# A change to a kernel

A Trainium2 kernel in raw Bass. Each change is traced through the code before it is run; then its result is given, and at the end why.

## The inputs

From the reference program:

~~~python
D_MODEL = 1024
BATCH = 1
SEQ = 256
DEPTH = 1
CHUNK = 64
N_ATTN_HEADS = 8
HEAD_DIM = 64
D_ATTN = N_ATTN_HEADS * HEAD_DIM
D_LRU = D_MODEL - D_ATTN
N_LRU_BLOCKS = 8
LRU_BLOCK = D_LRU // N_LRU_BLOCKS
CONV_WIDTH = 4
LRU_C = 8.0
N_IDX_HEADS = 8
IDX_DIM = 64
TOPK_MAX = 256
Q_BLOCK = 128
NUM_BUCKETS = 32
MAX_DISTANCE = 128
D_FF = 2816
N_MOD = 9
EPS = 1e-6
SPLIT_SIZES = (D_ATTN, D_ATTN, D_ATTN, N_IDX_HEADS * IDX_DIM, IDX_DIM, N_IDX_HEADS, D_LRU, D_LRU)
D_IN = sum(SPLIT_SIZES)
DEPTH_2 = 2
GRID_W = 64
CTX_LEN = 256
N_MIXERS = 3
ROPE_THETA = 10000.0
NEG_INF = -1e30
MLA_V = 64
MLA_HEADS = D_MODEL // MLA_V
MLA_NOPE = 64
MLA_ROPE = 32
MLA_QK = MLA_NOPE + MLA_ROPE
MLA_Q_LORA = 12 * MLA_V
MLA_KV_LORA = 4 * MLA_V
DIFF_HD = 64
DIFF_HEADS = D_MODEL // (2 * DIFF_HD)
DIFF_WIDTH = DIFF_HEADS * 2 * DIFF_HD
SWA_HD = 64
SWA_HEADS = D_MODEL // SWA_HD
SWA_KV_HEADS = 4
SWA_GROUP = SWA_HEADS // SWA_KV_HEADS
WINDOW = 128
PEER_HEADS = 8
PEER_KEYS = 128
def setup_inputs(seed=0):
    out = dict(first_inputs(seed))
    for name, value in second_inputs(seed + 1).items():
        if name != "x":
            out[name + "_2"] = value
    return out
def setup_inputs(seed=0):
    import zlib
    import numpy as np
    out = dict(_drawn_inputs(seed))
    spreads = {}
    factors = {'lru_conv_b': 3.784,
     'lru_b_a': 8.0,
     'lru_b_i': 8.0,
     'ffn2_post_g': 3.282,
     'norm_mix_2': 8.0,
     'norm_ffn_2': 4.815,
     'mla_g_cq_2': 8.0,
     'mla_g_ckv_2': 8.0,
     'mla_g_q_2': 8.0,
     'mla_g_k_2': 8.0,
     'diff_g_q_2': 8.0,
     'diff_g_k_2': 8.0,
     'diff_g_sub_2': 8.0}
    for name, (base, spread) in spreads.items():
        noise = np.random.default_rng([zlib.crc32(name.encode()), seed]).standard_normal(out[name].shape)
        drawn = base * np.exp(spread * noise) if base else spread * noise
        out[name] = jnp.asarray(drawn.astype(out[name].dtype))
    for name, factor in factors.items():
        out[name] = (out[name] * factor).astype(out[name].dtype)
    return out
~~~

## The kernel

This version passes the check below. Parts that the changes do not touch are left out, as marked.

~~~python
from contextlib import ExitStack
import itertools
import numpy as np
import concourse.bass as bass
from concourse import mybir
F32 = mybir.dt.float32
F32R = mybir.dt.float32r
U32 = mybir.dt.uint32
I32 = mybir.dt.int32
ALU = mybir.AluOpType
ACT = mybir.ActivationFunctionType
AX = mybir.AxisListType
P = 128
D = 1024
DT = D // P
SEQ = 256
# ... lines 17 to 22 left out
HD = 64
TOPK = 64
CHUNK = 64
MLA_HEADS = 16
MLA_NOPE = 64
MLA_ROPE = 32
MLA_QK = MLA_NOPE + MLA_ROPE
DIFF_HEADS = 8
PEER_HEADS = 8
# ... lines 32 to 37 left out
RING = 4
# ... lines 39 to 44 left out
CHUNKS = [
# ... lines 46 to 61 left out
N_RING = N_CHUNKS - SKIPPED
# ... lines 63 to 76 left out
    at, out = 0, {}
# ... lines 78 to 81 left out
COL_AT, N_COLS = _offsets(COLS)
ROW_AT, N_ROWS = _offsets(ROWS)
class Signal:
    def __init__(self, sem, base):
        self.sem, self.base = sem, base
    def at(self, n):
        return n + self.base
# ... lines 89 to 95 left out
class Core:
# ... lines 97 to 133 left out
        self.ps = ctx.enter_context(nc.psum_tensor("ps", [P, 8, 512], F32))
# ... lines 135 to 155 left out
    def col(self, name, i=0, n=None):
        at, width = COL_AT[name]
        n = width - i if n is None else n
        return self.cols[:, at + i:at + i + n]
    def row(self, name):
        at, width = ROW_AT[name]
# ... lines 162 to 177 left out
def each_chunk(eng, n, body, peel=RING):
# ... lines 179 to 182 left out
    done = peel
# ... lines 184 to 197 left out
    def __init__(self, k, g, n, at, bufs=2):
        self.k, self.g, self.n, self.bufs = k, g, n, bufs
        self.ahead = 0
# ... lines 201 to 256 left out
        self.following, following.ahead = following, n
    def tiles_to(self, following):
        following.w.ahead, following.ready = EARLY, self
# ... lines 260 to 264 left out
    def vector(self, dve):
        pass
# ... lines 267 to 292 left out
    def vector(self, dve):
        k = self.k
        dve.wait_ge(self.cond_high.sem, self.cond_high.at(1))
        dve.tensor_tensor(k.cs_parts[:, :, 0, 1], k.cs[:, 0:DT], k.cs_parts[:, :, 0, 0].bitcast(F32), ALU.subtract)\
           .then_inc(self.cond_low.sem, 1)
        self.following.early_lows(dve)
        dve.wait_ge(self.load.sem, self.load.at(16))
        dve.tensor_reduce(k.pair_sum[:], k.ident[:, 0:4].rearrange("p (j two) -> p j two", two=2), AX.X, ALU.add)\
           .then_inc(self.pair.sem, 1)
        self.lam.sums_of(dve)
        self.finish(dve)
# ... lines 304 to 309 left out
class Modulation(Stage):
# ... lines 311 to 337 left out
        def turn(j):
            pe.wait_ge(self.copied.sem, self.copied.at(j + 1))
            if j == 0:
                pe.wait_ge(pair.sem, pair.at(1))
            if j >= 2:
                pe.wait_ge(self.added.sem, self.added.at(j - 1))
            for q in range(4):
                mm = pe.matmul(k.ps[:, 2 + j % 2, q:q + 1], self.row[0:2, j % 2, q * P:(q + 1) * P],
                               k.pair_sum[0:2, 0:1], start=True, stop=True)
            mm.then_inc(self.turned.sem, 1)
# ... lines 348 to 360 left out
    def vector(self, dve):
        k, w = self.k, self.w
        k.enter(dve, self.s)
        bias = k.col("b_ada")
        def add(j):
            dve.wait_ge(self.turned.sem, self.turned.at(j + 1))
            dve.tensor_tensor(k.mod1[:, 4 * j:4 * j + 4], k.ps[:, 2 + j % 2, 0:4], bias[:, 4 * j:4 * j + 4], ALU.add)\
               .then_inc(self.added.sem, 1)
        for c in range(MOD_HEAD):
            w.low(dve, c + 4, c + 4)
            if c % 2 and c >= 3:
                add(c // 2 - 1)
        add(MOD_HEAD // 2 - 1)
        self.setup.lam.difference(dve)
        dve.wait_ge(self.added.sem, self.added.at(self.rows_done))
        dve.wait_ge(k.x_load.sem, k.x_load.at(16))
        dve.wait_ge(k.ones_ready.sem, k.ones_ready.at(1))
        dve.scalar_tensor_tensor(k.coef[:, 0, 0, :], k.mod1[:, DT:2 * DT], 1.0, k.col("ffn1_pre"), ALU.add, ALU.mult)\
           .then_inc(k.stage_done, 1)
class SideModulation:
# ... lines 381 to 444 left out
        self.done = 0
# ... lines 446 to 449 left out
    def gains(self, dve, blocks=(), layer=None):
        k = self.k
        kinds = (("ffn1_pre", "ffn1_post", 0.5), ("mix_pre", "mix_post", 1.0), ("ffn2_pre", "ffn2_post", 0.5))
        for b, which in blocks:
# ... lines 454 to 460 left out
        if layer is not None:
# ... lines 462 to 467 left out
class SideTurn:
    def __init__(self, side, g, ms, bank, blocks=(), layer=None, column=0):
        self.side, self.g, self.bank, self.blocks, self.layer = side, g, bank, blocks, layer
# ... lines 471 to 475 left out
    def tensor(self, pe):
        side, k = self.side, self.side.k
        for n, i in enumerate(self.which):
            pe.wait_ge(side.steps.sem, side.steps.at(side.totals[self.g][i][3]))
            total = side.sums[self.g][i]
            for q in range(DT):
                tile = total[:, q * P:(q + 1) * P] if len(total.shape) == 2 else total[:, q // 2, q % 2 * P:(q % 2 + 1) * P]
                at = self.column + n * DT + q
                mm = pe.matmul(k.ps[:, self.bank, at:at + 1], tile, k.ones[:, 0:1], start=True, stop=True)
        mm.then_inc(self.turned.sem, 1)
    def vector(self, dve):
        side, k = self.side, self.side.k
        dve.wait_ge(self.turned.sem, self.turned.at(1))
        for n, i in enumerate(self.which):
            layer, m, cond, _ = side.totals[self.g][i]
            at = slice(m * DT, (m + 1) * DT)
            if layer is None:
                out, bias = k.mod1[:, at], k.col("b_ada", m * DT, DT)
            else:
                out, bias = k.mod2[:, layer, at, cond - 1], k.col("b_ada2", N_MOD2 * layer + m * DT, DT)
            turned = k.ps[:, self.bank, self.column + n * DT:self.column + (n + 1) * DT]
            last = dve.tensor_tensor(out, turned, bias, ALU.add)
        last.then_inc(self.added.sem, 1)
        dve.wait_ge(self.added.sem, self.added.at(1))
        side.gains(dve, self.blocks, self.layer)
        dve.memset(k.small[:, 8:16], 0.0).then_inc(self.gained.sem, 1)
        dve.wait_ge(self.gained.sem, self.gained.at(1))
def mean_root(k, act, sums_ready, T, width, root_ready, region=None):
    act.wait_ge(sums_ready.sem, sums_ready.at(1))
    act.activation(k.root[:, 0:T], k.ps[:, 0, 0:T], ACT.Sqrt, bias=k.eps[:, 0:1],
                   scale=1.0 / width).then_inc(root_ready.sem, 1)
class Norm(Stage):
    source = None
    split_before = False
    def __init__(self, k, parts, high=None, before=None, after=None, sq=None, late=None):
        self.late = late
        self.sq = k.hT if sq is None else sq
        self.k, self.s, self.parts, self.high, self.before, self.after = k, k.stage(), parts, high, before, after
        self.highs = k.count_of("norm_highs", DT * len(parts)) if high is not None else None
# ... lines 515 to 526 left out
    def scalar(self, act):
# ... lines 528 to 535 left out
        for turn in (self.before, self.late):
# ... lines 537 to 539 left out
        for t in range(DT):
            for lo, hi, _, shift in self.parts:
                n += 1
                act.wait_ge(self.scaled.sem, self.scaled.at(n))
                out = k.hT if self.high is None else self.high
                last = act.activation(out[:, t, lo:hi], k.hT[:, t, lo:hi], ACT.Identity, bias=shift[:, t:t + 1])
                if self.high is not None:
# ... lines 547 to 555 left out
        for turn in (self.late, self.after):
            if turn:
                turn.tensor(pe)
    def vector(self, dve):
        k = self.k
        k.enter(dve, self.s)
        T = self.hi - self.lo
# ... lines 563 to 580 left out
        for t in range(DT):
# ... lines 582 to 585 left out
            if t and self.high is not None:
                low(t - 1)
        if self.high is not None:
# ... lines 589 to 591 left out
class PostNorm(Stage):
    ahead = source = None
    def __init__(self, k, gain, at, before, after=None):
        self.k, self.s, self.gain, self.before, self.after = k, k.stage(), gain, before, after
# ... lines 596 to 608 left out
    def scalar(self, act):
# ... lines 610 to 613 left out
        if self.ahead:
            self.ahead.high(act, 0, 0, early=True)
        mean_root(k, act, self.sums, SEQ, D, self.root)
        if self.ahead:
            self.ahead.high(act, 1, 1, early=True)
# ... lines 619 to 628 left out
    def vector(self, dve):
        k = self.k
        k.enter(dve, self.s)
        if self.before:
            self.before.vector(dve)
        if self.ahead:
            self.ahead.low(dve, 0, 0, early=True)
        dve.wait_ge(self.root.sem, self.root.at(1))
        dve.reciprocal(k.rstd[:, 0:SEQ], k.root[:, 0:SEQ]).then_inc(self.inverse.sem, 1)
        dve.wait_ge(self.inverse.sem, self.inverse.at(1))
        def add(t):
            dve.wait_ge(self.scaled.sem, self.scaled.at(t + 1))
            dve.tensor_tensor(k.xT[:, t, 0:SEQ], k.xT[:, t, 0:SEQ], self.sq[:, t, :], ALU.add)\
               .then_inc(self.x_ready.sem if t < DT - 1 else k.stage_done, 1)
        for t in range(DT):
            dve.scalar_tensor_tensor(self.sq[:, t, :], self.y[:, t, :], self.gain[:, t:t + 1], k.rstd[:, 0:SEQ],
                                     ALU.mult, ALU.mult).then_inc(self.scaled.sem, 1)
            if t:
                add(t - 1)
        add(DT - 1)
class FeedForward(Stage):
    BANKS = (0, 1, 6, 7)
    def __init__(self, k, name, h, side, group):
        self.k, self.s, self.h, self.side, self.group = k, k.stage(), h, side, group
        self.w = SplitWeights(k, FIRST[name + "_up"], FT + FT // 2, 0)
        self.act = k.split_room(8192 + 2048, 2, FT, SEQ)
        at = 10240 + 2 * FT * SEQ
# ... lines 656 to 663 left out
    def tensor(self, pe):
        k, w = self.k, self.w
        early_products(pe, self.ready, w, self.h,
                       lambda f, j: k.ps[:, self.BANKS[f], j * SEQ:(j + 1) * SEQ], shared=True)
        def up(f, r, i):
# ... lines 669 to 673 left out
            for j in range(2):
                n = 0
                for t in range(DT):
                    for a, b in PARTS:
                        mm = pe.matmul(k.ps[:, self.BANKS[r % 4], j * SEQ:(j + 1) * SEQ], w.tile(r, a, j * DT + t),
# ... lines 679 to 681 left out
        def down(c, r, i):
            w.wait(pe, c + FT)
            for j in range(2):
                pe.wait_ge(self.low.sem, c * 2 + self.low.at(j + 1))
                for t in range(DT):
                    for a, b in PARTS:
                        mm = pe.matmul(k.ps[:, 2 + t // 2, (t % 2) * SEQ:(t % 2 + 1) * SEQ], w.tile(r + FT, a, j * DT + t),
                                       self.act[:, b, one(c * 2 + j), :].rearrange("p a t -> p (a t)"),
                                       start=first(c, 1) and j == 0 and t % 2 == 0 and a == b, stop=True,
                                       skip_group_check=True)
# ... lines 692 to 694 left out
    def scalar(self, act):
# ... lines 696 to 701 left out
        def up(f, r, i):
# ... lines 703 to 706 left out
            act.activation(self.silu[:, r % 2, :], k.ps[:, self.BANKS[r % 4], 0:SEQ], ACT.Silu).then_inc(self.silu_ready.sem, 1)
# ... lines 708 to 714 left out
    def vector(self, dve):
# ... lines 716 to 724 left out
        def up(f, r, i):
# ... lines 726 to 730 left out
            dve.tensor_tensor(self.raw[:, r % 2, :], self.silu[:, r % 2, :],
                              k.ps[:, self.BANKS[r % 4], SEQ:2 * SEQ], ALU.mult).then_inc(self.hidden.sem, 1)
# ... lines 733 to 748 left out
class Projections(Stage):
    ORDER = (7, 8, 6, 4, 5, 9, 10, 0, 1, 2, 3)
    CHUNKS = len(ORDER)
# ... lines 752 to 790 left out
    def scalar(self, act):
        k, w = self.k, self.w
        k.enter(act, self.s)
        act.dma_start(k.mix.bias, k.io["rel_table"]).then_inc(k.bias_ready.sem, 16)
# ... lines 795 to 842 left out
class MixRoom:
    def __init__(self, k):
# ... lines 845 to 848 left out
        self.bias = k.room(18944, 2, HEADS1, SEQ)
        self.xl, self.ki, self.wi, self.qi, self.gl, self.q, self.kk = 0, 4, 5, 6, 10, 14, 18
class Recurrence:
    def __init__(self, k):
        self.k = k
        m, at = k.mix, 23040
# ... lines 855 to 914 left out
    def sigmoids(self, act, g):
# ... lines 916 to 918 left out
        out, bias = self.t["ri"[g]], ("b_a", "b_i")[g]
        for c in range(4):
            last = act.activation(out[:, c, :], k.ps[:, 4 + 2 * g + c // 2, (c % 2) * SEQ:(c % 2 + 1) * SEQ], ACT.Sigmoid,
                                  bias=k.col(bias, c, 1))
# ... lines 923 to 938 left out
    def vector(self, dve, step):
        t, chain = self.t, self.chain
        if step == 0:
            dve.wait_ge(self.acts.sem, self.acts.at(4))
            chain(dve.tensor_tensor(t["sq"], t["a"], t["a"], ALU.mult))
        elif step == 1:
            dve.scalar_tensor_tensor(t["b"], t["sq"], 1.0, t["b"], ALU.add, ALU.mult).then_inc(self.steps.sem, 1)
        elif step == 6:
            dve.wait_ge(self.acts.sem, self.acts.at(5))
            chain(dve.tensor_tensor(t["b"], t["b"], t["i"], ALU.mult))
        elif 7 <= step < 11:
            c = step - 7
            ins = dve.tensor_tensor_scan(t["h"][:, c, :], t["a"][:, c, :], t["b"][:, c, :], 0.0, ALU.mult, ALU.add)
            if c == 3:
                chain(ins)
        elif step == 11:
            dve.tensor_tensor(t["h"], t["h"], t["gelu"], ALU.mult).then_inc(self.steps.sem, 1)
# ... lines 956 to 969 left out
    def roots(self, act):
        k = self.k
        act.wait_ge(self.sums.sem, self.sums.at(1))
        act.activation(k.root[:, 0:SEQ], k.ps[:, 7, 0:SEQ], ACT.Sqrt, bias=k.eps[:, 0:1],
# ... lines 974 to 981 left out
class Indexer:
    def __init__(self, k):
        self.k = k
        at = 6656
# ... lines 986 to 990 left out
        self.scores = k.count_of("index_scores", 16)
# ... lines 992 to 996 left out
    def turn(self, pe):
        k, m = self.k, self.k.mix
        for q in range(2):
            mm = pe.transpose(k.ps[:, 2, q * 8:q * 8 + 8], m.proj[0:8, m.wi, q * P:(q + 1) * P], k.ident[0:8, 0:8])
        mm.then_inc(self.turned.sem, 1)
    def products(self, pe, group):
        k, m = self.k, self.k.mix
        for u in range(4 * group, 4 * group + 4):
# ... lines 1005 to 1008 left out
            pe.matmul(k.ps[:, 4 + u % 4, 0:SEQ], m.proj[half, m.qi + h // 2, q * P:(q + 1) * P], m.proj[half, m.ki, :],
                      start=True, stop=True).then_inc(self.scores.sem, 1)
    def relus_of(self, act, group):
        k = self.k
        for u in range(4 * group, 4 * group + 4):
            act.wait_ge(self.scores.sem, self.scores.at(u + 1))
# ... lines 1015 to 1047 left out
    def mask(self, dve):
# ... lines 1049 to 1052 left out
        for q in range(2):
            dve.tensor_tensor(m.bias[:, q, :, :], m.bias[:, q, :, :],
                              self.score[:, q, :].unsqueeze(1).to_broadcast([P, HEADS1, SEQ]), ALU.add)
class Unit:
    def __init__(self, q, keys, values, out, bias=None, weight=None, head=None, scale=None):
        self.scale = scale
        self.q, self.keys, self.values, self.out = q, keys, values, out
        self.bias, self.weight, self.head = bias, weight, head
        self.n = 128 * len(values)
        self.width = values[0].shape[-1]
class Attention(Stage):
    def __init__(self, k, units, at, scale=None, turn=None, turned=None, beside=None, side=None, paired=False):
        self.paired = paired
        self.beside, self.side = beside, side
        self.k, self.s, self.units, self.scale, self.turn, self.buf = k, k.stage(), units, scale, turn, turned
        n, heads = len(units), len(turn or ())
        self.probs = k.room(at, 2, 512)
        self.probsT = k.room(at + 1024, 2, 512)
        self.logits = k.room(at + 3584, 3, SEQ) if units[0].bias is not None else None
# ... lines 1072 to 1074 left out
        self.scores = k.count_of("attn_scores", n)
        self.max = k.count_of("attn_max", n)
        self.exps = k.count_of("attn_exps", n)
        self.turns = k.count_of("attn_probs_turned", n)
        self.copies = k.count_of("attn_probs_copied", n)
        self.values = k.count_of("attn_values", n)
        self.outs = k.count_of("attn_outs", n)
        self.dve_chain = k.count_of("attn_dve_chain", n + sum(u.bias is not None for u in units)
                                  + sum(u.weight is not None for u in units)
# ... lines 1084 to 1093 stand in the diff
            pe.wait_ge(self.head_copied.sem, self.head_copied.at(2 * h + j))
        d = self.turn[h][j][0].shape[-1]
        for t, src in enumerate(self.turn[h][j]):
            mm = pe.transpose(k.ps[0:d, 7, t * P:(t + 1) * P], src, k.ident)
        mm.then_inc(self.head_turned.sem, 1)
    def copy_head(self, act, h, j):
        k = self.k
        if h >= 2:
            act.wait_ge(self.scores.sem, self.scores.at(self.first_of[h - 1]))
        act.wait_ge(self.head_turned.sem, self.head_turned.at(2 * h + j + 1))
        d = self.turn[h][j][0].shape[-1]
        w = P * len(self.turn[h][j])
        act.activation(self.buf[0:d, h % 2, j, 0:w], k.ps[0:d, 7, 0:w], ACT.Copy).then_inc(self.head_copied.sem, 1)
    def next_head(self, u):
        x = self.units[u]
        j = u - self.first_of[x.head] if self.turn else 2
        return [(x.head + 1, j)] if j < 2 and x.head + 1 < len(self.turn) else []
    def tensor(self, pe):
        k, units = self.k, self.units
        self.source.wait_bank(pe)
        if self.side:
            self.side.tensor(pe)
        k.enter(pe, self.s)
        def score(u, n):
            last = units[u + n - 1]
# ... lines 1119 to 1130 stand in the diff
            if u >= 2:
                pe.wait_ge(self.copies.sem, self.copies.at(u - 1))
            for j in range(x.n // P):
                mm = pe.transpose(k.ps[:, 2 + u % 2, j * P:(j + 1) * P], self.probs[:, u % 2, j * P:(j + 1) * P], k.ident)
            mm.then_inc(self.turns.sem, 1)
# ... lines 1136 to 1143 stand in the diff
            mm.then_inc(self.values.sem, 1)
        if self.turn:
            self.turn_head(pe, 0, 0)
            self.turn_head(pe, 0, 1)
        n = len(units)
        for step in range(-3, n):
            if step + 3 < n:
                for h, j in self.next_head(step + 3):
                    self.turn_head(pe, h, j)
                if not self.paired:
# ... lines 1154 to 1158 left out
            if step >= 0:
                value(step)
        if self.beside:
            self.beside.tensor(pe)
    def scalar(self, act):
        k = self.k
        k.enter(act, self.s)
# ... lines 1166 to 1184 stand in the diff
        k, units = self.k, self.units
        k.enter(dve, self.s)
        chain = Chain(dve, self.dve_chain)
        if self.side and self.turn:
            self.side.vector(dve)
        def row_max(u):
            x = units[u]
# ... lines 1192 to 1198 stand in the diff
            nmax = self.nmax[:, u % 3:u % 3 + 1]
            ins = dve.tensor_reduce(nmax, src, AX.X, ALU.max, negate=True)
            if x.scale is not None:
                chain(ins)
                ins = dve.tensor_tensor(nmax, nmax, x.scale, ALU.mult)
            ins.then_inc(self.max.sem, 1)
        def copy(u):
            x = units[u]
            dve.wait_ge(self.turns.sem, self.turns.at(u + 1))
            if u >= 2:
                dve.wait_ge(self.values.sem, self.values.at(u - 1))
            dve.tensor_copy(self.probsT[:, u % 2, 0:x.n], k.ps[:, 2 + u % 2, 0:x.n]).then_inc(self.copies.sem, 1)
        def out(u):
            x = units[u]
            share = self.share[:, u % 2:u % 2 + 1]
            chain(dve.reciprocal(share, self.total[:, u % 4:u % 4 + 1]))
            dve.wait_ge(self.values.sem, self.values.at(u + 1))
            result = self.result(u)
            if x.weight is None:
                ins = dve.tensor_scalar(x.out, result, share, None, ALU.mult)
            else:
                chain(dve.tensor_tensor(share, share, x.weight, ALU.mult))
                dve.wait_ge(self.outs.sem, self.outs.at(u))
                ins = dve.scalar_tensor_tensor(x.out, result, share, x.out, ALU.mult, ALU.add)
            ins.then_inc(self.outs.sem, 1)
        n = len(units)
# ... lines 1225 to 1238 stand in the diff
    m = k.mix
    units = []
    m.attn = k.room(m.scratch + 2560, 2, 512)
    for pair, q, odd in itertools.product(range(HEADS1 // 2), range(2), range(2)):
            h, half = 2 * pair + odd, slice(64 * odd, 64 * odd + 64)
            units.append(Unit(m.proj[half, m.q + h // 2, q * P:(q + 1) * P], m.proj[half, m.kk + h // 2, :],
                              [m.v[:, j, h * HD:(h + 1) * HD] for j in range(2)],
                              m.attn[:, q, h * HD:(h + 1) * HD], bias=m.bias[:, q, h, :]))
    return Attention(k, units, m.scratch, scale=HD ** -0.5, beside=lru, side=side, paired=True)
class TurnNormed(Stage):
# ... lines 1249 to 1256 left out
    def scalar(self, act):
# ... lines 1258 to 1263 left out
        act.activation(self.root, self.ms, ACT.Sqrt, bias=k.eps[:, 0:1], scale=1.0 / 512).then_inc(self.squares.sem, 1)
# ... lines 1265 to 1269 left out
    def vector(self, dve):
        k, m = self.k, self.k.mix
        k.enter(dve, self.s)
        dve.wait_ge(self.squares.sem, self.squares.at(3))
        dve.reciprocal(self.inv, self.root).then_inc(self.scaled.sem, 1)
        dve.wait_ge(self.scaled.sem, self.scaled.at(1))
        for q in range(2):
            dve.tensor_scalar(m.attn[:, q, :], m.attn[:, q, :], self.inv[:, q:q + 1], None,
                              ALU.mult).then_inc(self.scaled.sem, 1)
        self.lru.out(dve)
        self.finish(dve, (self.moved, 1))
# ... lines 1281 to 1303 left out
    def vector(self, dve):
        k = self.k
        k.enter(dve, self.s)
        dve.wait_ge(k.chunk_products, self.g + 4)
        dve.memset(k.small[:, 0:8], 0.0).then_inc(k.stage_done, 1)
# ... lines 1309 to 1317 left out
class TokenProduct(Stage):
    def __init__(self, k, name, n_k, tiles, lhs, out, at=None, norm=None, steps={}, norm_rows={}, chain=None):
# ... lines 1320 to 1323 left out
        self.w = SplitWeights(k, self.g, self.chunks, at) if at is not None else None
# ... lines 1325 to 1335 left out
        for at, (n, t) in enumerate(quads):
# ... lines 1337 to 1355 left out
    def copies(self, eng, odd, split, step):
        k, done = self.k, 0
        for n, tiles in enumerate(self.tiles):
            last = ((n + 1) * self.n_k - 1) // 4
            if self.w:
                while done < min(last + 2, self.chunks):
                    split(done)
                    step(done)
                    done += 1
# ... lines 1365 to 1368 left out
            for tile in tiles:
                if tile % 2 == odd:
                    out = self.out(n, tile)
                    src = self.k.ps[:, 4 * (n % 2) + tile, :]
                    if len(out.shape) == 3:
                        src = src.rearrange("p (h d) -> p h d", d=out.shape[-1])
                    yield out, src
    def scalar(self, act):
# ... lines 1377 to 1386 left out
        for out, src in self.copies(act, 0, lambda c: self.w.high(act, c, c), step):
            act.activation(out, src, ACT.Copy).then_inc(self.act_copied.sem, 1)
    def vector(self, dve):
        self.k.enter(dve, self.s)
        chain = Chain(dve, self.chain) if self.norm else None
        def step(c):
            for name, j in self.steps.get(c, ((), ()))[1]:
                if name == "prepare":
                    self.norm.prepare(dve, chain)
                elif name == "sums":
                    self.norm.sums(dve, chain, j)
                elif name == "scale":
                    self.norm.scale(dve, chain, j)
                else:
                    self.norm.rotate(dve, chain, j)
        for out, src in self.copies(dve, 1, lambda c: self.w.low(dve, c, c), step):
            dve.tensor_copy(out, src).then_inc(self.dve_copied.sem, 1)
        self.finish(dve, (self.act_copied, self.even[-1]), (self.dve_copied, self.odd[-1]))
# ... lines 1405 to 1407 left out
        self.k, self.s, self.g, self.side = k, k.stage(), FIRST["mla_down"], side
# ... lines 1409 to 1456 left out
    def vector(self, dve):
        self.k.enter(dve, self.s)
        self.side.begin(dve, self.side.MLA_LATER)
        self.side.run(self.side.total // 3)
        self.gate.vector(dve)
        self.side.run(self.side.total)
        self.finish(dve, (self.copied, 5))
# ... lines 1464 to 1466 left out
class LatentNorm(Stage):
# ... lines 1468 to 1484 left out
    def scalar(self, act):
        k = self.k
        for j, (lo, hi, _) in enumerate(self.parts):
            act.wait_ge(self.sums.sem, self.sums.at(j + 1))
            act.activation(self.roots[j][:], k.ps[:, j, :], ACT.Sqrt, bias=k.eps[:, 0:1],
# ... lines 1490 to 1520 left out
class HeadNorm(Stage):
    def __init__(self, k, jobs, tmp_at, inside=None, side=None):
        self.k, self.jobs, self.tmp_at, self.side = k, jobs, tmp_at, side
# ... lines 1524 to 1537 left out
    def roots(self, act, j):
        act.wait_ge(self.summed.sem, self.summed.at(j + 1))
        act.activation(self.stats[j], self.stats[j], ACT.Sqrt, bias=self.k.eps[:, 0:1],
# ... lines 1541 to 1580 left out
    def vector(self, dve):
        self.k.enter(dve, self.s)
        chain = Chain(dve, self.chain)
        for j in range(len(self.jobs)):
            self.sums(dve, chain, j)
            self.scale(dve, chain, j)
            if self.jobs[j][3]:
                self.rotate(dve, chain, j)
        self.finish(dve)
class LatentHeads:
    GROUPS = ((0, 5), (5, 10), (10, 16))
    def __init__(self, k, q, keys, rope, tables, rooms, keys_room):
        self.k, self.q, self.keys, self.rope, self.tables = k, q, keys, rope, tables
# ... lines 1594 to 1596 left out
        self.both = stats
# ... lines 1598 to 1619 left out
    def squares(self, act, j):
        source, out = (self.keys[:, :, :, 0:MLA_NOPE], self.keys_tmp) if j == 3 else self.group(j)[:2]
# ... lines 1622 to 1631 left out
    def roots(self, act, j):
        act.wait_ge(self.summed.sem, self.summed.at(j + 1))
        at = 64 * (j - 2)
        act.activation(self.both[:, at:at + 64], self.both[:, at:at + 64], ACT.Sqrt, bias=self.k.eps[:, 0:1],
                       scale=1.0 / MLA_QK).then_inc(self.rooted.sem, 1)
    def scale(self, dve, chain, j):
# ... lines 1638 to 1644 left out
        nope, rope = self.keys[:, :, :, 0:MLA_NOPE], self.keys[:, :, :, MLA_NOPE:]
# ... lines 1646 to 1651 left out
    def turn(self, dve, chain, x, at):
        cos, sin, nf = self.tables
        heads, d = x.shape[2:]
        for t in range(2):
            pair = x[:, t, :, d - 4 * nf:d].rearrange("p h (rc two f) -> p h rc two f", two=2, f=nf)
            x1, x2 = pair[:, :, :, 0, :], pair[:, :, :, 1, :]
            w = heads * 2 * nf
            tmp = [self.tmp(at + (4 * t + i) * w, heads, 2, nf) for i in range(4)]
            c, s = (v[:, 2 * nf * t:2 * nf * (t + 1)].rearrange("p (rc f) -> p rc f", f=nf).unsqueeze(1)
                    .to_broadcast([P, heads, 2, nf]) for v in (cos, sin))
            dve.tensor_tensor(tmp[0], x1, c, ALU.mult)
            dve.tensor_tensor(tmp[1], x2, s, ALU.mult)
            dve.tensor_tensor(tmp[2], x1, s, ALU.mult)
            chain(dve.tensor_tensor(tmp[3], x2, c, ALU.mult))
            dve.tensor_tensor(x1, tmp[0], tmp[1], ALU.subtract)
            chain(dve.tensor_tensor(x2, tmp[2], tmp[3], ALU.add))
# ... lines 1668 to 1694 left out
    def vector(self, dve):
        k = self.k
        k.enter(dve, self.s)
        for c in range(DT):
            dve.wait_ge(self.highs.sem, self.highs.at(c + 1))
            dve.tensor_tensor(self.low[:, c, :], k.ps[:, c, 0:P * self.a.shape[1]],
                              self.high[:, c, :].bitcast(F32), ALU.subtract)\
               .then_inc(self.lows.sem if c < DT - 1 else k.stage_done, 1)
            if c == 1:
                self.following.low(dve, 0, 0, early=True)
        self.following.low(dve, 1, 1, early=True)
class GatedProduct(Stage):
    def __init__(self, k, name, a, at, parts, side=None):
        self.k, self.s, self.a, self.parts, self.side = k, k.stage(), a, parts, side
        self.w = SplitWeights(k, FIRST[name], 4, at)
        self.x_ready = k.count_of("x_ready", DT - 1)
    ahead = None
# ... lines 1712 to 1716 left out
    def tensor(self, pe):
        k, w = self.k, self.w
        T = self.a[0].shape[2]
# ... lines 1720 to 1730 left out
    def scalar(self, act):
# ... lines 1732 to 1734 left out
        self.ahead.early_highs(act)
    def vector(self, dve):
        k = self.k
        k.enter(dve, self.s)
        if self.side:
            self.side.vector(dve)
        for c in range(4):
            self.w.low(dve, c, c)
        for n in range(DT):
            self.w.wait_used(dve, n // 2)
            for lo, hi, gate in self.parts:
                last = dve.scalar_tensor_tensor(k.xT[:, n, lo:hi], k.ps[:, n, lo:hi], gate[:, n:n + 1],
                                                k.xT[:, n, lo:hi], ALU.mult, ALU.add)
            last.then_inc(self.x_ready.sem if n < DT - 1 else k.stage_done, 1)
            if n == 5:
                self.ahead.early_lows(dve)
# ... lines 1751 to 1769 left out
def mla_stages(k, side, mla_gate, peer_gain):
    q, keys = k.room(0, 4, MLA_HEADS, MLA_QK), k.room(6144, 4, MLA_HEADS, MLA_QK)
# ... lines 1772 to 1774 left out
    def kv_out(n, tile):
        return keys[:, tile, 8 * n:8 * n + 8, 0:MLA_NOPE] if n < 2 else v[:, tile, 512 * (n - 2):512 * (n - 1)]
# ... lines 1777 to 1780 left out
    heads_norm = LatentHeads(k, q, keys, rope, tables, (0, 2176), 20480)
# ... lines 1782 to 1797 left out
    units = []
    for h in range(MLA_HEADS):
        for t in four:
            own = four if t < 2 else [2, 3]
            at = own[0] * P
            units.append(Unit(turned[0:MLA_QK, h % 2, 0, tile(t)], turned[0:MLA_QK, h % 2, 1, at:512],
                              [v[:, j, 64 * h:64 * h + 64] for j in own], out[:, t, 64 * h:64 * h + 64], head=h,
                              scale=heads_norm.q_stat[:, t, h:h + 1]))
    heads = [[[x[:, t, h, :] for t in four] for x in (q, keys)] for h in range(MLA_HEADS)]
    stages.append(Attention(k, units, 20480, turn=heads, turned=turned, side=peer_gain))
# ... lines 1808 to 1812 left out
def diff_stages(k, normed, second_rest):
    q, keys, v = k.room(0, 2, 16, HD), k.room(2048, 4, 16, HD), k.room(6144, 4, D)
    out, turned = k.room(14336, 2, DIFF_HEADS, 2 * HD), k.room(16384, 2, 2, 512)
    rows = [x.rearrange("p t h d -> p t (h d)") for x in (q, keys)] + [v]
# ... lines 1817 to 1819 left out
    stages = [
        TokenProduct(k, "diff_qkv", DT, [[0, 1]] * 2 + [four] * 4, lambda part, t, r: normed[part][:, t, tile(r)],
                     lambda n, r: rows[n // 2][:, r, 512 * (n % 2):512 * (n % 2 + 1)], at=10240,
                     norm=HeadNorm(k, [(q, k.row("dg_q"), HD ** -0.5, tables), (keys, k.row("dg_k"), 1.0, tables)],
# ... lines 1824 to 1829 left out
    units = []
    for h in range(DIFF_HEADS):
        for t in range(2):
            for m in range(2):
                half = slice(64 * m, 64 * m + 64)
                units.append(Unit(turned[half, h % 2, 0, tile(t)], turned[half, h % 2, 1, :],
                                  [v[:, j, P * h:P * h + P] for j in four], out[:, t, h, :],
                                  weight=k.lam[:, 0:1] if m else None, head=h))
    heads = [[[x[:, t, 2 * h:2 * h + 2, :].rearrange("p m d -> p (m d)") for t in ts]
              for x, ts in ((q, (0, 1)), (keys, four))] for h in range(DIFF_HEADS)]
    stages.append(Attention(k, units, 18432, turn=heads, turned=turned, paired=True))
# ... lines 1841 to 1881 left out
    def vector(self, dve):
        self.k.enter(dve, self.s)
        each_chunk(dve, 8, lambda c, r, i: self.w.low(dve, c, r))
        self.finish(dve, (self.copied, 8), (self.kept, 16))
class PeerScores(Stage):
    def __init__(self, k, l, n, high, queries, scores):
        self.k, self.s, self.g, self.n, self.q, self.scores = k, k.stage(), FIRST[f"peer{l}_keys"], n, queries, scores
# ... lines 1889 to 1911 left out
    def vector(self, dve):
        k = self.k
        k.enter(dve, self.s)
        dve.wait_ge(self.moved.sem, self.moved.at(1))
        dve.wait_ge(self.copied.sem, self.copied.at(self.n))
        dve.memset(k.small[:, 8:16], 0.0).then_inc(k.chunk_products, 1)
        dve.wait_ge(k.chunk_products, self.g + 1)
        self.finish(dve)
# ... lines 1920 to 1948 left out
class GatheredHidden:
# ... lines 1950 to 1967 left out
        self.buffer, self.before, last, uses = [], [], {}, {}
# ... lines 1969 to 1993 left out
    def gpsimd(self, pool, pair):
        rows = self.k.io["u_rows"]
        while self.issued < PAIRS:
            s = self.issued
            before, b = self.before[s], self.buffer[s]
            ready = 8 if before is None else self.pair_of[before] + 1
# ... lines 2000 to 2003 left out
            if before is not None:
# ... lines 2005 to 2037 left out
        dve.scalar_tensor_tensor(row, row, 1.0, self.own, ALU.mult, ALU.mult, accum_out=self.dots[:, s:s + 1])\
# ... lines 2039 to 2044 left out
class PeerHidden(PeerTable):
    def __init__(self, k, l, T, scores, at):
# ... lines 2047 to 2063 left out
        self.scores = scores
        at = iter(np.cumsum([at + n * HC * P, 256, 256, 256, 2048, 128, 128, 128, 128, 128, 128, 2048, 512, 512, 512]).tolist())
# ... lines 2066 to 2110 left out
    def sync(self, sp, load):
        k = self.k
        def body(c, f, i, step, halves=(0, 1)):
# ... lines 2114 to 2129 left out
        def lots(c, f, i, step, halves=(0, 1)):
            if halves[-1] == 0:
                return
            done = c - self.route_pairs + 1
            if done % self.block_pairs == 0:
                sp.wait_ge(self.copied.sem, self.copied.at(2 * done))
            if done >= self.block_pairs:
                for n in range(each):
                    piece(done % self.block_pairs * each + n, done // self.block_pairs - 1)
# ... lines 2139 to 2149 left out
        def body(c, f, i, step, halves=(0, 1)):
# ... lines 2151 to 2164 left out
        def lots(c, f, i, step, halves=(0, 1)):
# ... lines 2166 to 2196 left out
    def tensor(self, pe):
# ... lines 2198 to 2201 left out
        def body(c, f, i, step, halves=(0, 1)):
# ... lines 2203 to 2216 left out
        def turn():
            pe.wait_ge(self.cut.sem, self.cut.at(1))
            for route, out in zip(self.route_parts, self.parts):
                for j in range(self.T // P):
                    mm = pe.transpose(out[:, j * P:(j + 1) * P], route[:, j, :], self.ident_half)
            mm.then_inc(self.turns.sem, 1)
        def lots(c, f, i, step, halves=(0, 1)):
            for q in halves:
# ... lines 2225 to 2227 left out
                for u in range(LOT):
                    for n in range(2):
                        mm = pe.matmul(k.ps[:, 2 + u // 4, (u % 4) * P:(u % 4 + 1) * P],
                                       self.hot_columns[:, q, u // 2, :, u % 2], self.hot_rows[:, q, n, u // 2, :, u % 2],
                                       start=n == 0, stop=n == 1, skip_group_check=True)
                mm.then_inc(self.products.sem, 1)
        self.walk(pe, body, turn, lots)
    def top(self, dve, chain, rows, values, places, pause):
        n = rows.shape[1]
        for lo in (0, 8):
            for r in range(n):
                ins = dve.max(values[:, r, lo:lo + 8], rows[:, r, :])
            chain(ins)
            pause()
            for r in range(n):
                ins = dve.max_index(places[:, r, lo:lo + 8], values[:, r, lo:lo + 8], rows[:, r, :])
            chain(ins)
            pause()
            if lo == 0:
                for r in range(n):
                    ins = dve.match_replace(rows[:, r, :], values[:, r, 0:8], rows[:, r, :], NEG)
                chain(ins)
                pause()
    def route(self, dve, chain, j, pause):
        h, t = PEER_HEADS, PEER_TOPK
        self.top(dve, chain, self.scores[:, j, :, :], self.v, self.i.bitcast(U32), pause)
# ... lines 2254 to 2326 left out
class GatheredValues:
    def __init__(self, k, values, hidden):
# ... lines 2329 to 2360 left out
class PeerValues(PeerTable):
    def __init__(self, k, l, T, hidden, side=None):
        super().__init__(k, l, T, "v")
        self.side = side
# ... lines 2365 to 2459 left out
    def tensor(self, pe):
        k = self.k
        k.enter(pe, self.s)
        def body(c, f, i, step):
            pe.wait_ge(k.chunk_products, c + (self.g + 1))
            pe.wait_ge(self.w_low.sem, c + self.w_low.at(1))
            if self.l:
                for j in range(2):
                    for q in range(2):
                        for n, (a, b) in enumerate(PARTS_BY_TOKENS):
                            for half in range(2):
                                at = j * D + half * 512
                                mm = pe.matmul(k.ps[:, 2 * q + half, :], self.weighted[:, f % 2, b, j, q * P:(q + 1) * P],
                                               self.v[:, f % 2, a, at:at + 512], start=first(c, 1) and j == 0 and n == 0,
                                               stop=True, skip_group_check=True)
                mm.then_inc(self.products.sem, 1)
                return
            for j in range(2):
                for t in range(DT):
                    for n, (a, b) in enumerate(PARTS):
                        mm = pe.matmul(k.ps[:, t, self.from_token:self.from_token + self.T], self.v[:, f % 2, a, j * D + t * P:j * D + (t + 1) * P],
                                       self.weighted[:, f % 2, b, j, :], start=first(c, 1) and j == 0 and n == 0,
                                       stop=True, skip_group_check=True)
# ... lines 2483 to 2500 left out
    def vector(self, dve):
        k = self.k
        k.enter(dve, self.s)
        dve.wait_ge(self.turned.sem, self.turned.at(1))
        for c in range(DT):
            for lo, hi, gate in self.parts:
                last = dve.scalar_tensor_tensor(k.xT[:, c, lo:hi], k.ps[:, c, lo:hi], gate[:, c:c + 1],
                                                k.xT[:, c, lo:hi], ALU.mult, ALU.add)
            last.then_inc(self.x_ready.sem if c < DT - 1 else k.stage_done, 1)
# ... lines 2510 to 2531 left out
    def vector(self, dve):
        k = self.k
        k.enter(dve, self.s)
        for q in range(2):
            dve.tensor_copy(self.rows[:, q, 512:D], k.ps[:, 2 * q + 1, :]).then_inc(self.dve_copied.sem, 1)
        for c in range(DT):
            dve.wait_ge(self.turned.sem, self.turned.at((c | 1) + 1))
            last = dve.scalar_tensor_tensor(k.xT[:, c, 0:SEQ], k.ps[:, 4 + c // 2, c % 2 * SEQ:(c % 2 + 1) * SEQ],
                                            self.gate[:, c:c + 1], k.xT[:, c, 0:SEQ], ALU.mult, ALU.add)
        last.then_inc(k.stage_done, 1)
def peer_stages(k, l, side=None, gate=None):
    T = BOTH if l == 0 else SEQ
# ... lines 2544 to 2548 left out
    scores = k.room(work, T // P, 2 * PEER_HEADS, P)
    before = [Norm(k, [p[:4] for p in parts], high, after=gate), PeerQuery(k, l, T, (high, k.hT_split[:, :, 0:T]), queries),
              PeerScores(k, l, T // P, high, queries, scores)]
    hidden = PeerHidden(k, l, T if l else T - GATHERED, scores, work)
    values = PeerValues(k, l, hidden.T, hidden, side)
    return before + [
            hidden, values,
            PeerAddTurned(k, parts[0][4], 0) if l else PeerAdd(k, [(a, b, g) for a, b, _, _, g in parts], values.gather)]
# ... lines 2557 to 2579 left out
def program(nc, io):
    with ExitStack() as ctx:
# ... lines 2582 to 2585 left out
        side = SideModulation(k)
        turn = lambda g, ms, bank, **more: SideTurn(side, g, ms, bank, **more)
        shift = lambda j: k.mod1[:, j * DT:(j + 1) * DT]
        h = lambda at: (k.split_room(at, DT, SEQ), k.hT_split[:, :, 0:SEQ])
        h_ffn, h_mix = h(8192), h(k.mix.scratch + 8192)
        h_diff = (k.split_room(18432, DT, BOTH), k.hT_split)
        after = 18944
# ... lines 2593 to 2599 stand in the diff
        peer_gain = turn(2, (3, 4), 2, layer=(0, 1))
        peer_gate = turn(2, (5,), 7)
        second_gain = turn(3, (0, 1), 1, layer=(1, 0))
        second_rest = turn(3, (2, 3, 4, 5), 7, layer=(1, 1), column=SEQ)
        lru = Recurrence(k)
        setup = Setup(k, side, DiffLambda(k))
        stages = [
# ... lines 2607 to 2613 left out
            mix_attention(k, lru, ffn2_gain),
# ... lines 2615 to 2642 left out
        for stage, following in zip(stages, stages[1:]):
            if isinstance(following, Norm) and isinstance(stage, (PostNorm, GatedProduct)) and following.following:
                stage.ahead, following.split_before = following.following, True
        stages.append(Store(k))
        with nc.Block() as block:
            @block.sync
            def _(sp):
# ... lines 2650 to 2660 left out
                done = mixer + Projections.CHUNKS
                for c in range(mixer, done):
                    load(c, c % RING)
                for stage in stages:
                    if isinstance(stage, (PeerHidden, PeerValues)):
                        load_chunks(sp, done, stage.g + RING, load)
                        stage.sync(sp, load)
                        done = min(stage.g + stage.pairs + RING, N_RING)
                load_chunks(sp, done, N_RING, load)
# ... lines 2670 to 2732 left out
    both = np.stack([pos // 64, pos % 64], 1).astype(np.float32)
# ... lines 2734 to 2772 left out
def kernel(**inputs):
# ... lines 2774 to 2782 left out
    out = r.results[0]["out"]
    return np.ascontiguousarray(out.transpose(1, 0, 2).reshape(D, SEQ).T)[None]
~~~

## The check

Each version is built for the chip and then run in the instruction-level simulator with its race detector on. The run must end, and the outputs must be finite and agree with the reference within bounds. A version can fail by a data race, a semaphore race, a deadlock, NaN or inf, wrong values, a read of memory that it has not written, or a refusal by the build. The simulator fills memory that was never written with NaN and refuses most reads of bytes that still belong to an earlier tile.

## Change 1, to the kernel above

~~~diff
--- before.py
+++ after.py
@@ -1084,10 +1084,15 @@
                                   + sum(u.scale is not None for u in units))
         self.head_turned = k.count_of("attn_head_turned", 2 * heads)
         self.head_copied = k.count_of("attn_head_copied", 2 * heads)
+        if paired:
+            self.banks, self.results = ((0, 1, 4, 6), (5,)) if turn else ((0, 1, 4, 7), (5, 6))
+        else:
+            self.banks, self.results = (0, 1, 4), (5, 6)
         self.first_of = {u.head: i for i, u in reversed(list(enumerate(units)))} if turn else {}
-    BANKS = (0, 1, 4)
     def result(self, u):
-        return self.k.ps[:, 5 + u % 2, 0:self.units[u].width]
+        return self.k.ps[:, self.results[u % len(self.results)], 0:self.units[u].width]
+    def bank(self, u):
+        return self.banks[u % len(self.banks)]
     def turn_head(self, pe, h, j):
         k = self.k
         if h or j:
@@ -1119,12 +1124,12 @@
             for i in range(u, u + n):
                 if self.turn and self.first_of[units[i].head] == i:
                     pe.wait_ge(self.head_copied.sem, self.head_copied.at(2 * units[i].head + 2))
-            if u + n > 3:
+            if u + n > len(self.banks):
                 done = self.exps if last.bias is None else self.max
-                pe.wait_ge(done.sem, done.at(u + n - 3))
+                pe.wait_ge(done.sem, done.at(u + n - len(self.banks)))
             for i in range(u, u + n):
                 x = units[i]
-                pe.matmul(k.ps[:, self.BANKS[i % 3], 0:x.n], x.q, x.keys, start=True, stop=True).then_inc(self.scores.sem, 1)
+                pe.matmul(k.ps[:, self.bank(i), 0:x.n], x.q, x.keys, start=True, stop=True).then_inc(self.scores.sem, 1)
         def turn(u):
             x = units[u]
             pe.wait_ge(self.exps.sem, self.exps.at(u + 1))
@@ -1136,8 +1141,8 @@
         def value(u):
             x = units[u]
             pe.wait_ge(self.copies.sem, self.copies.at(u + 1))
-            if u >= 2:
-                pe.wait_ge(self.outs.sem, self.outs.at(u - 1))
+            if u >= len(self.results):
+                pe.wait_ge(self.outs.sem, self.outs.at(u + 1 - len(self.results)))
             for j, v in enumerate(x.values):
                 mm = pe.matmul(self.result(u), self.probsT[:, u % 2, j * P:(j + 1) * P], v,
                                start=j == 0, stop=j == len(x.values) - 1)
@@ -1166,19 +1171,21 @@
         if self.turn:
             self.copy_head(act, 0, 0)
             self.copy_head(act, 0, 1)
+        for ahead in range(2):
+            for h, j in self.next_head(ahead):
+                self.copy_head(act, h, j)
         for u, x in enumerate(self.units):
-            for ahead in range(0 if u == 0 else u + 2, u + 3):
-                for h, j in self.next_head(ahead) if ahead < len(self.units) else ():
-                    self.copy_head(act, h, j)
             act.wait_ge(self.max.sem, self.max.at(u + 1))
             if u >= 2:
                 act.wait_ge(self.turns.sem, self.turns.at(u - 1))
             if u >= 4:
                 act.wait_ge(self.outs.sem, self.outs.at(u - 3))
-            src = k.ps[:, self.BANKS[u % 3], 0:x.n] if x.bias is None else self.logits[:, u % 3, :]
+            src = k.ps[:, self.bank(u), 0:x.n] if x.bias is None else self.logits[:, u % 3, :]
             act.activation(self.probs[:, u % 2, 0:x.n], src, ACT.Exp, bias=self.nmax[:, u % 3:u % 3 + 1],
                            scale=1.0 if x.scale is None else x.scale,
                            accum_out=self.total[:, u % 4:u % 4 + 1]).then_inc(self.exps.sem, 1)
+            for h, j in self.next_head(u + 2) if u + 2 < len(self.units) else ():
+                self.copy_head(act, h, j)
             if self.beside:
                 self.beside.scalar(act, u)
     def vector(self, dve):
@@ -1192,7 +1199,7 @@
             dve.wait_ge(self.scores.sem, self.scores.at(u + 1))
             if u >= 3:
                 dve.wait_ge(self.exps.sem, self.exps.at(u - 2))
-            src = k.ps[:, self.BANKS[u % 3], 0:x.n]
+            src = k.ps[:, self.bank(u), 0:x.n]
             if x.bias is not None:
                 chain(dve.scalar_tensor_tensor(self.logits[:, u % 3, :], src, self.scale, x.bias, ALU.mult, ALU.add))
                 src = self.logits[:, u % 3, :]
@@ -1225,14 +1232,14 @@
         for step in range(-3, n):
             if step + 3 < n:
                 row_max(step + 3)
+            if self.side and not self.turn and step == -2:
+                self.side.vector(dve)
             if 0 <= step + 1 < n:
                 copy(step + 1)
             if step >= 0:
                 out(step)
                 if self.beside:
                     self.beside.vector(dve, step)
-                if self.side and not self.turn and step == 3:
-                    self.side.vector(dve)
         dve.wait_ge(self.outs.sem, self.outs.at(n))
         dve.memset(k.small[:, 0:8], 0.0).then_inc(k.stage_done, 1)
 def mix_attention(k, lru, side):
@@ -2593,7 +2600,7 @@
         ffn1_post = turn(0, (2,), 7, blocks=[(0, 1)])
         mix_gain = turn(0, (3, 4), 6, blocks=[(1, 0)])
         post_gains = turn(0, (5, 8), 7, blocks=[(1, 1), (2, 1)])
-        ffn2_gain = turn(0, (6, 7), 7, blocks=[(2, 0)])
+        ffn2_gain = turn(0, (6, 7), 6, blocks=[(2, 0)])
         mla_gain = turn(1, (1,), 6, layer=(0, 0))
         mla_shift = turn(1, (0,), 7)
         mla_gate = turn(1, (2,), 6)
~~~

### Trace

1. Diff in order, facts only.
 - `__init__`: per-instance `banks`/`results`. Paired with turn (diff): (0,1,4,6) and (5,). Paired without turn (mix): (0,1,4,7) and (5,6). Unpaired (mla): (0,1,4) and (5,6).
 - `result`, `bank`: indexed modulo those lengths.
 - `score`: the reuse wait goes from 3 to `len(self.banks)`, on `exps` or `max`.
 - `value`: the `outs` wait depends on `len(self.results)`.
 - `scalar`: head copies for units 0 and 1 come before the loop; the copy for unit u+2 moves after the Exp of u.
 - `row_max`: source is `bank(u)`.
 - `vector`: the mix side turn moves from step 3 to step -2.
 - `ffn2_gain`: bank 7 becomes 6, columns 0 to 15.

2. Score banks, mix. Sixteen units have bias, so `done` is `max`. A pair (4,5) has u+n = 6 and waits `max.at(2)`, covering units 0 and 1, the prior owners of banks 0 and 1. Pair (6,7) waits `max.at(4)`, covering units 2 and 3 in banks 4 and 7. Pair (14,15) waits `max.at(12)`, covering 10 and 11. Does `max` cover the PSUM read? The bank is read by `chain(dve.scalar_tensor_tensor(self.logits...` and the reduction that increments `max` follows that chained instruction, reading `logits`. The bank is free when `max` rises.

3. Score banks, diff. There are 8*2*2 = 32 units without bias, so `done` is `exps`. Pair (4,5) waits exps 2; pair (6,7) waits exps 4, freeing banks 4 and 6 of units 2 and 3; pair (30,31) waits exps 28. The Exp waits `max.at(u + 1)`, so both readers of the bank are finished. With single-unit issue in mla, unit 3 waits exps 1 and unit 63 waits exps 61: the same three-bank count as before.

4. Do the rings that stay at three collide now that four score banks exist? `logits` and `nmax` use u%3, but `row_max(u)` still has `dve.wait_ge(self.exps.sem, self.exps.at(u - 2))`; unit 3 therefore waits for Exp 0 before slot 0 is rewritten. `probs` is u%2 with `turns.at(u - 1)`, and `total` is u%4 with `outs.at(u - 3)`. None depends on the bank count.

5. Result banks. Diff uses only bank 5, width 128. Unit 1 waits `outs.at(1)`, unit 2 `outs.at(2)`, unit 31 `outs.at(31)`: each time the previous `out` has completed its read. Two-bank stages: unit 2 waits outs 1, equal to the old `u - 1`. Can the single bank deadlock? Vector at step s-1 performs `copy(s)` and then `out(s-1)`, which needs values s, produced by PE `value(s-1)`. PE `value(s)` needs copies s+1 and outs s, both from Vector step s-1. `copy(s)` needs turns s+1. The `score` and `turn` calls in the step loop are partly left out, but the wait added concerns only a unit one position back. Nothing in Vector step s-1 needs `value(s)`, so no cycle closes.

6. Diff bank 6 was a result bank and bank 7 stays the head-turn bank (`k.ps[0:d, 7, ...]`). The new score in bank 6 first occurs at unit 3, after `k.enter(pe, self.s)`. Nothing else printed in this stage names bank 6, since `side` is absent for diff and `second_rest` has bank 7. The `probs` transposes keep 2 and 3. No overlap.

7. Paired matmuls use halves 0:64 and 64:128, thus different row tiles, which the Trainium skill forbids to write one bank at once. Pairs land in (0,1) and (4,7) or (4,6), always distinct. The next pair's banks differ from this pair's too.

8. ACT order, diff and mla, four units per head. `next_head(0)` gives (1,0), `next_head(1)` gives (1,1), units 2 and 3 give nothing, unit 4 gives (2,0). New ACT order: copies (0,0), (0,1), (1,0), (1,1), Exp 0, Exp 1, Exp 2, copy (2,0), Exp 3, copy (2,1). Every index 0..n-1 is still visited once, in the same order.
 Could copy (1,1) before Exp 0 starve PE? PE turns (1,1) at step -2; before it, score 0 needs only head_copied 2, and turn (1,1) needs head_copied 3 from copy (1,0). No Exp is needed first.
 Middle trip: turn (2,1) at PE step 2 needs head_copied 5, from copy (2,0) after Exp 2. Exp 2 needs max 3 and turns 1. The turn of (2,0) is issued at step 1, waiting head_copied 4, already reached. Unit 8 needs head_copied 6, from copy (2,1) after Exp 3, needing max 4 and turns 2, which belong to units far behind 8. Pair (8,9) also needs exps 6; Exp 5 is preceded on ACT by copy (2,1), whose turn PE made at step 2. Last head: (7,1) is copied after Exp 23, and unit 28 consumes it. No cycle.

9. Does the later copy overwrite a head buffer in use? `copy_head` keeps `scores.at(self.first_of[h - 1])`: head 2 waits scores 4, all of head 0, whose buffer 0 it refills. The bank-7 reuse keeps its `head_copied` wait.

10. The side turn in mix. PE runs `self.side.tensor(pe)` before `k.enter`, after `self.source.wait_bank(pe)`, now into bank 6. Its exact wait is left out. Printed earlier users treat 6 and 7 alike: `4 + u % 4` for index scores ends with unit 14 in 6 and 15 in 7; the sigmoids of g=1 read bank 6 for c = 0, 1 and bank 7 for c = 2, 3, bank 6 first. On the strict-FIFO Scalar queue the bank-7 readers come later, so a wait for those reads covers bank 6. The unseen wait remains a small risk.

11. Does bank 6 clash with `value(1)`? Vector step -2 runs `side.vector`, whose reads end in `last.then_inc(self.added.sem, 1)` followed by `dve.wait_ge(self.added.sem, self.added.at(1))`. Only at step 0 does `copy(1)` raise copies to 2, for which `value(1)` waits. The side read precedes the first result write in bank 6. `value(0)` uses bank 5. `turned` comes from PE work placed before the attention, so the earlier Vector wait does not block on attention. Side matmuls are all single groups in disjoint columns.

12. Bank 7 in mix: the old tenant of the side turn is gone. `beside.tensor(pe)` runs after `value(15)`; the lru sums are read from bank 7 by `roots`. Unit 15's bank-7 read is done at Vector step 12, before `copy(15)` at step 14, which `value(15)` awaits. Ordered. No leftover `BANKS` appears in Attention: `score`, Exp and `row_max` all use `bank`; FeedForward has its own.

13. The riskiest new access is the early bank-6 side write with its hidden `wait_bank`; the reuse inside the stage closes through `added` and `copies`. The counts match every ring and the ACT reorder leaves no cycle. The forecast is a pass.

Verdict before the run: it passes the check (chance of passing: 86 in 100).

### Result

The version passed the check. It also gave the right result on a Trainium2 chip.

## Why change 1 passed

A near version failed with a data race:

~~~text
PsumBankConflict: PSUM bank conflict (core 0): DVE READ(ps) and the earlier PE WRITE(ps) both use PSUM bank 5, partitions 0-31, and nothing orders them: the earlier instruction is PE instruction #2362 and engine DVE is only synchronized with PE instructions through #2356.
Prior Instruction I-14556 :  PE Matmult out=[dt.float32@ps_set+2816:[[4096, 128], [1, 64]]] in=[dt.float32@arena_set+6208:[[31500, 128], [1, 64]], dt.float32@arena_set+10368:[[31500, 128], [1, 128]]] start_tensor_calc=False stop_tensor_calc=True tile_size=(128, 128) tile_position=(0, 0)  update:S[attn_values]++1
[cut]
~~~

From that version to this one (the hunks that bear on the fault; 6 others are left out):

~~~diff
--- before.py
+++ after.py
@@ -1085,8 +1085,13 @@
         self.head_turned = k.count_of("attn_head_turned", 2 * heads)
         self.head_copied = k.count_of("attn_head_copied", 2 * heads)
+        if paired:
+            self.banks, self.results = ((0, 1, 4, 6), (5,)) if turn else ((0, 1, 4, 7), (5, 6))
+        else:
+            self.banks, self.results = (0, 1, 4), (5, 6)
         self.first_of = {u.head: i for i, u in reversed(list(enumerate(units)))} if turn else {}
-    BANKS = (0, 1, 4, 6)
     def result(self, u):
-        return self.k.ps[:, 5, u % 2 * SEQ:u % 2 * SEQ + self.units[u].width]
+        return self.k.ps[:, self.results[u % len(self.results)], 0:self.units[u].width]
+    def bank(self, u):
+        return self.banks[u % len(self.banks)]
     def turn_head(self, pe, h, j):
         k = self.k
@@ -1137,9 +1142,9 @@
             x = units[u]
             pe.wait_ge(self.copies.sem, self.copies.at(u + 1))
-            if u >= 2:
-                pe.wait_ge(self.outs.sem, self.outs.at(u - 1))
+            if u >= len(self.results):
+                pe.wait_ge(self.outs.sem, self.outs.at(u + 1 - len(self.results)))
             for j, v in enumerate(x.values):
                 mm = pe.matmul(self.result(u), self.probsT[:, u % 2, j * P:(j + 1) * P], v,
-                               start=j == 0, stop=True, skip_group_check=True)
+                               start=j == 0, stop=j == len(x.values) - 1)
             mm.then_inc(self.values.sem, 1)
         if self.turn:
~~~

The likeliest break is a result bank that TensorE refills while VectorE still reads another result there. The skill's PSUM page decides it: two engines on one bank and quadrant collide even at disjoint columns.

Here `self.results[u % len(self.results)]` and `self.outs.at(u + 1 - len(self.results))` agree. With `(5, 6)`, consecutive units use different banks, and unit 2 waits outs 1, so unit 0's read of bank 5 is finished. With `(5,)`, unit 1 waits outs 1 and unit 31 waits outs 31, so bank 5 has no pending reader.

The near version put every result in bank 5 at `u % 2 * SEQ` but kept `self.outs.at(u - 1)`. That wait covers unit u-2, the owner of the same half, and not unit u-1 in the other half. The message fits: the PE write at `ps_set+2816` is 5*512+256, an odd unit's half, it carries `attn_values`, and nothing orders it against a VectorE read of bank 5. The reading instruction's line is cut; likely it is `out` of the preceding even unit. The 64-wide output rules out the diff stage, whose width is 128. The near version on the chip: not run.

The trace in hindsight. Step 5 decided it: it matched the `outs` wait to both result layouts, so each bank's previous reader is finished. Step 8 has one false claim. It is headed "diff and mla", yet says "Last head: (7,1) is copied after Exp 23". That holds for diff; mla has 16 heads, so its last copy is (15,1), after Exp 55, for unit 60. The order argument is unaffected. Step 10 rested on the left-out `wait_bank` and guessed that a bank-7 wait covers bank 6; step 5 admitted partly hidden loop lines, and step 12 relied on hidden lru matmuls. The pass shows no race or deadlock from those lines in this run.

To carry over. When PSUM results are moved between banks, recount the reuse wait per bank rather than per column range: the write must wait for the last VectorE read of any column in that bank and quadrant.
